# A change to a kernel

A Trainium2 kernel in Tile. Each change is traced through the code before it is run; then its result is given, and at the end why.

## The inputs

From the reference program:

~~~python
D_MODEL = 2048
BATCH = 1
SEQ = 256
DEPTH = 1
MEM_LEN = 256
N_BRANCH = 4
MIX_WIDTH = D_MODEL // 4
NSA_HEAD_DIM = 64
NSA_HEADS = MIX_WIDTH // NSA_HEAD_DIM
NSA_KV_GROUPS = 2
NSA_GQA = NSA_HEADS // NSA_KV_GROUPS
NSA_N_BRANCH = 3
NSA_CMP_LEN = 32
NSA_CMP_STRIDE = 16
NSA_SEL_BLOCK = 64
NSA_N_SEL = 16
NSA_WINDOW = 512
NSA_Q_BLOCK = 128
NSA_FORCE_SCORE = 1e6
HGRN_HEAD_DIM = 128
HGRN_HEADS = MIX_WIDTH // HGRN_HEAD_DIM
HGRN_CHUNK = 64
HGRN_F_MIN = 1e-6
POOL_WINDOWS = (2, 4, 8, 16)
POOL_GROUPS = 4
POOL_GROUP_DIM = MIX_WIDTH // POOL_GROUPS
SG_CHUNK = 128
SG_HEADS = 4
SG_HEAD_DIM = MIX_WIDTH // SG_HEADS
X_HEADS = 4
X_HEAD_DIM = 128
X_WIDTH = X_HEADS * X_HEAD_DIM
D_FF = 5632
CONV_WIDTH = 3
LN_EPS = 1e-5
NEG_INF = -1e30
DEEPNORM_ALPHA = (2 * DEPTH) ** 0.25
DEEPNORM_BETA = (8 * DEPTH) ** -0.25
W_IN_COLS = sum(IN_SPLITS)
kernel_name = 'hybrid_nsa_hgrn2_pool_sgu_deepnorm'
~~~

The reference program's inputs, by name, type and shape:

~~~text
x: float32 [1, 256, 2048]
mem: float32 [1, 256, 2048]
w_in: float32 [1, 2048, 13080]
nsa_cmp_pos: float32 [1, 2, 32, 64]
nsa_cmp_w: float32 [1, 2, 32, 64, 64]
hgrn_lb_logits: float32 [1, 512]
hgrn_norm_g: float32 [1, 512]
pool_w: float32 [1, 4, 128, 128]
pool_scale: float32 [1, 512]
sg_ln_g: float32 [1, 512]
sg_ln_b: float32 [1, 512]
sg_w: float32 [1, 4, 128, 128]
sg_b: float32 [1, 4, 128]
w_branch: float32 [1, 4, 512, 2048]
w_mix_out: float32 [1, 2048, 2048]
ln_mix_g: float32 [1, 2048]
ln_mix_b: float32 [1, 2048]
mem_ln_g: float32 [2048]
mem_ln_b: float32 [2048]
xattn_q: float32 [1, 2048, 512]
xattn_k: float32 [1, 2048, 512]
xattn_v: float32 [1, 2048, 512]
xattn_o: float32 [1, 512, 2048]
ln_x_g: float32 [1, 2048]
ln_x_b: float32 [1, 2048]
ffn_in: float32 [1, 2048, 11264]
ffn_conv_w: float32 [1, 3, 5632]
ffn_conv_b: float32 [1, 5632]
ffn_out: float32 [1, 5632, 2048]
ln_ffn_g: float32 [1, 2048]
ln_ffn_b: float32 [1, 2048]
~~~

## The kernel

This version passes the check below.

~~~python
from contextlib import ExitStack
import numpy as np
import concourse.bass as bass
import concourse.tile as tile
from concourse import mybir
from concourse._compat import with_exitstack
F32 = mybir.dt.float32
F32R = mybir.dt.float32r
AF = mybir.ActivationFunctionType
ALU = mybir.AluOpType
AX = mybir.AxisListType
P = 128
T = 256
D = 2048
FF = 5632
EPS = 1e-5
ALPHA = 2.0 ** 0.25
NEG = -1e32
C_ID = 0
C_D0 = 128
C_D1 = 256
C_DC = 512
C_RM = 544
C_EPS = 545
C_MEMG = 546
C_MEMB = 562
C_MIXG = 578
C_MIXB = 594
C_LXG = 610
C_LXB = 626
C_PSC = 642
C_CW = 646
C_CB = 778
C_POS = 822
C_SEL = 886
C_END = 1014
def PLAN(v0):
    t = [3, 5, 7, 9] + [11, 12] + [13, 13, 14, 15, 15, 15] + [16, 16, 17, 17, 17, 17]
    return {v0 + i: v0 + a for i, a in enumerate(t)}
def PLAN2(v0):
    t = [15, 15, 15, 15, 15, 15, 17, 17, 18, 19, 20, 21]
    return {v0 + 6 + i: v0 + a for i, a in enumerate(t)}
FS = 6
WAIT2 = (5, 5)
LEVELS = (64, 32, 16, 8, 4, 2, 1)
CH_F, CH_Q, CH_I, CH_G = "hf", "hq", "hi", "hg"
@with_exitstack
def trunk_kernel(ctx: ExitStack, tc: tile.TileContext, A, out: bass.AP):
    nc = tc.nc
    ctx.enter_context(tc.manual_schedule())
    p_raw = ctx.enter_context(tc.tile_pool(name="raw", bufs=3))
    p_wh = ctx.enter_context(tc.tile_pool(name="wh", bufs=4))
    p_wl = ctx.enter_context(tc.tile_pool(name="wl", bufs=4))
    p_g = ctx.enter_context(tc.tile_pool(name="g", bufs=32))
    p_h = ctx.enter_context(tc.tile_pool(name="h", bufs=8))
    p_c = ctx.enter_context(tc.tile_pool(name="c", bufs=1))
    p_s = ctx.enter_context(tc.tile_pool(name="s", bufs=8))
    p_mm = ctx.enter_context(tc.tile_pool(name="mm", bufs=4, space=bass.MemoryType.PSUM))
    p_sd = ctx.enter_context(tc.tile_pool(name="sd", bufs=4, space=bass.MemoryType.PSUM))
    uid = [0]
    def nm(s):
        uid[0] += 1
        return f"{s}_{uid[0]}"
    def g_tile(shape, dt=F32, s="g"):
        return p_g.tile(shape, dt, tag="g", name=nm(s))
    def h_tile(shape, dt=F32, s="h"):
        return p_h.tile(shape, dt, tag="h", name=nm(s))
    def s_tile(n, s="s"):
        return p_s.tile([P, n], F32, tag=f"s{n}", name=nm(s))
    def mm_ps(s="mm"):
        return p_mm.tile([P, 512], F32, tag="mm", name=nm(s))
    def sd_ps(s="sd"):
        return p_sd.tile([P, 512], F32, tag="sd", name=nm(s))
    def rf(ap):
        return ap.bitcast(F32)
    V, S, G, PE = nc.vector, nc.scalar, nc.gpsimd, nc.tensor
    def split(h_out, l_out, src):
        S.copy(h_out, src)
        V.tensor_sub(l_out, src, rf(h_out))
    units = A["units"]
    st = {"dma": 0, "prep": 0}
    raws = {}
    preps = {}
    xraw = []
    XT = []
    def issue_x(k0, n):
        r = xraw[k0 // 4]
        nc.sync.dma_start(r[:, k0 % 4:k0 % 4 + n, :], A["xT"][:, k0:k0 + n, :])
    def issue_dma():
        u = st["dma"]
        if u >= len(units):
            return
        src, n = units[u]
        if u < 4:
            xraw.append(g_tile([P, 4, T], s="xtraw"))
        r = p_raw.tile([P, 4, n], F32, tag="raw", name=nm("raw"))
        rr = r.rearrange("p a n -> p (a n)")
        if u == 0:
            issue_x(0, 1)
            for q in range(4):
                nc.sync.dma_start(rr[:, q * n:(q + 1) * n], src[:, q * n:(q + 1) * n])
                if q < 3:
                    issue_x(q + 1, 1)
        else:
            if u < 4:
                issue_x(4 * u, 4)
            nc.sync.dma_start(rr, src)
        raws[u] = r
        st["dma"] += 1
    deep = 290
    spill = {i for i in range(8, deep) if i % 3 == 2}
    plan, plan2 = {}, {}
    def prep_one():
        i = st["prep"]
        u, hh = divmod(i, 2)
        if u >= len(units):
            return
        while st["dma"] <= u:
            issue_dma()
        n = units[u][1]
        r = raws[u]
        if i in spill:
            wh, wl = g_tile([P, 2, n], F32R, s="wh"), g_tile([P, 2, n], F32R, s="wl")
        else:
            wh = p_wh.tile([P, 2, n], F32R, tag="wh", name=nm("wh"))
            wl = p_wl.tile([P, 2, n], F32R, tag="wl", name=nm("wl"))
        if i < 8:
            x2 = g_tile([P, 2, 2, T], F32R, s="xT")
            XT.append(x2)
            step_ = 1 if i < 2 else 2
            for q in range(0, 2, step_):
                split(x2[:, q:q + step_, 0, :], x2[:, q:q + step_, 1, :], xraw[u][:, 2 * hh + q:2 * hh + q + step_, :])
                split(wh[:, q:q + step_, :], wl[:, q:q + step_, :], r[:, 2 * hh + q:2 * hh + q + step_, :])
        else:
            split(wh, wl, r[:, 2 * hh:2 * hh + 2, :])
        preps[i] = (wh, wl)
        st["prep"] += 1
        if hh == 1:
            del raws[u]
            issue_dma()
    cur = [0]
    def next_half(ahead=None):
        i = cur[0]
        cur[0] += 1
        if ahead is None:
            ahead = 4 if 8 <= i < deep - 4 else 2
        prep_to(plan.get(i, i + ahead))
        return preps.pop(i)
    def prep_to(i):
        while st["prep"] <= min(i, 2 * len(units) - 1):
            prep_one()
    active = []
    def step():
        for gen in list(active):
            try:
                next(gen)
            except StopIteration:
                active.remove(gen)
    def drain():
        while active:
            step()
    def tm_half(ps, X, hb, nk, w, t):
        wh, wl = w
        n = wh.shape[2]
        for j in range(2):
            first = hb == 0 and j == 0
            last = hb == nk // 2 - 1 and j == 1
            xh = X[hb][:, j, 0, t * P:(t + 1) * P]
            xl = X[hb][:, j, 1, t * P:(t + 1) * P]
            PE.matmul(ps[:, :n], xh, wh[:, j, :], start=first, stop=False)
            PE.matmul(ps[:, :n], xh, wl[:, j, :], start=False, stop=False)
            PE.matmul(ps[:, :n], xl, wh[:, j, :], start=False, stop=last)
    def skewed(parts, evac, keep=None):
        base = cur[0]
        ws = []
        for t in range(2):
            ps = keep[t] if keep else None
            for k, (X, hb, nk, ev) in enumerate(parts):
                if t == 0:
                    ws.append(next_half())
                if ps is None:
                    ps = mm_ps()
                tm_half(ps, X, hb, nk, ws[k], t)
                if ev is not None:
                    evac(ps, ev, t)
                    ps = None
                if t == 1:
                    prep_to(plan2.get(base + k, base + len(parts) + k))
                step()
    def chunk_tm(X, nk, evac):
        ps = [mm_ps(), mm_ps()]
        for hb in range(nk // 2):
            w = next_half()
            for t in range(2):
                tm_half(ps[t], X, hb, nk, w, t)
            if hb == nk // 2 - 1:
                evac(ps)
            step()
    def chunk_fm(X, nk, evac, alloc=None):
        ps = [(alloc or mm_ps)() for _ in range(4)]
        for hb in range(nk // 2):
            wh, wl = next_half()
            for c in range(4):
                for j in range(2):
                    first = hb == 0 and j == 0
                    last = hb == nk // 2 - 1 and j == 1
                    x2 = X[hb][:, j, :, :].rearrange("p a t -> p (a t)")
                    if first:
                        PE.matmul(ps[c], wh[:, j, c * P:(c + 1) * P], x2, start=True, stop=False)
                    PE.matmul(ps[c][:, :T], wl[:, j, c * P:(c + 1) * P], X[hb][:, j, 0, :], start=False, stop=False)
                    if not first:
                        PE.matmul(ps[c], wh[:, j, c * P:(c + 1) * P], x2, start=False, stop=last)
            if hb == nk // 2 - 1:
                evac(ps)
            step()
    def fm_sum(dst, ps, scale=1.0, shape=None):
        tmp = h_tile([P, T], s="fmt")
        S.activation(tmp, ps[:, T:], AF.Copy, scale=scale)
        src, t2 = ps[:, :T], tmp[:, :]
        if shape is not None:
            src, t2 = shape(src), shape(t2)
        V.scalar_tensor_tensor(dst, src, scale, t2, op0=ALU.mult, op1=ALU.add)
    cst = p_c.tile([P, C_END], F32, tag="cst", name="cst")
    ident = cst[:, C_ID:C_ID + P]
    eps = cst[:, C_EPS:C_EPS + 1]
    def consts():
        while st["dma"] < 4:
            yield
        nc.sync.dma_start(cst, A["cst"])
    def load(name, shape, s, pool=g_tile):
        t_ = pool(shape, s=s)
        G.dma_start(t_, A[name])
        return t_
    def load_row(name, n, s, pool=h_tile):
        t_ = pool([P, n], s=s)
        G.dma_start(t_, A[name].partition_broadcast(P))
        return t_
    BR = {}
    def br_alloc(n):
        BR[n] = [g_tile([P, 2, 2, T], F32R, s=f"br{n}") for _ in range(2)]
    done = set()
    hg = {}
    def hg_f(ps):
        fs = g_tile([P, 2, 512], s="hgf")
        for t in range(2):
            S.activation(fs[:, t, :], ps[t], AF.Sigmoid)
        hg["f"] = fs
    def hg_q(ps):
        hg["qk"] = [g_tile([P, 4, 2, P], s="qk") for _ in range(2)]
        for h in range(4):
            tmp = h_tile([P, T], s="fmt")
            S.copy(tmp, ps[h][:, T:])
            for t in range(2):
                V.tensor_add(hg["qk"][t][:, h, 1, :], ps[h][:, t * P:(t + 1) * P], tmp[:, t * P:(t + 1) * P])
        hg["q_ok"] = True
    def hg_i(ps):
        iv = g_tile([P, 2, 512], s="hgi")
        for t in range(2):
            S.copy(iv[:, t, :], ps[t])
        hg["i"] = iv
    def hg_g(ps):
        sg = g_tile([P, 2, 512], s="hgs")
        ng = load_row("norm_g", 512, "ng")
        for t in range(2):
            S.activation(sg[:, t, :], ps[t], AF.Silu)
            V.tensor_mul(sg[:, t, :], sg[:, t, :], ng)
        hg["sg"] = sg
    def hgrn():
        while st["dma"] < 5:
            yield
        lg = h_tile([P, 512], s="lg")
        nc.sync.dma_start(lg, A["lb_logits"].partition_broadcast(P))
        lbt = h_tile([P, 512], s="lb")
        oml = h_tile([P, 512], s="oml")
        hgm_raw = g_tile([P, 1024], s="hgmr")
        nc.sync.dma_start(hgm_raw, A["hgM"][:, 0:1024])
        hgm_raw2 = h_tile([P, 512], s="hgmr2")
        nc.sync.dma_start(hgm_raw2, A["hgM"][:, 640:1152])
        yield
        V.tensor_sub(lbt, lg, lg)
        S.activation(lbt, lbt, AF.Exp)
        yield
        V.reciprocal(oml, lbt)
        yield
        V.tensor_mul(lbt, lbt, oml)
        V.tensor_sub(lbt, lbt, lbt)
        V.tensor_scalar(oml, lbt, -1.0, 1.0, op0=ALU.mult, op1=ALU.add)
        hgm = g_tile([P, 1024], F32R, s="hgm")
        G.tensor_copy(hgm, hgm_raw)
        hgm2 = h_tile([P, 512], F32R, s="hgm2")
        G.tensor_copy(hgm2, hgm_raw2)
        hmask = load("hgmask", [P, 8, P], "hmask")
        yield
        while "f" not in hg:
            yield
        fs = hg["f"]
        lf = g_tile([P, 2, 512], s="lf")
        for t in range(2):
            f = fs[:, t, :]
            V.tensor_mul(f, f, oml)
            V.tensor_add(f, f, lbt)
            V.tensor_scalar(f, f, 1e-6, None, op0=ALU.max)
            S.activation(lf[:, t, :], f, AF.Ln)
            V.tensor_scalar(f, f, -1.0, 1.0, op0=ALU.mult, op1=ALU.add)
            yield
        lh = g_tile([P, 2, 512], F32R, s="lh")
        ll = g_tile([P, 2, 512], F32R, s="ll")
        for t in range(2):
            split(lh[:, t, :], ll[:, t, :], lf[:, t, :])
            yield
        while "q_ok" not in hg:
            yield
        qk = hg["qk"]
        for t in range(2):
            pt = sd_ps()
            for h in range(4):
                PE.transpose(pt[:, h * P:(h + 1) * P], fs[:, t, h * P:(h + 1) * P], ident)
            S.copy(qk[t][:, :, 0, :], pt.rearrange("p (h t) -> p h t", h=4))
            yield
        at = {}
        xs = {}
        def stage_a(h, t):
            x = g_tile([P, 8, P], s="X")
            for q in range(2):
                pe = sd_ps()
                for k, w in enumerate((lh, ll)):
                    c0 = t * P + q * 512
                    lhsT = w[:, t, h * P:(h + 1) * P]
                    rhs = hgm[:, c0:c0 + 512] if c0 + 512 <= 1024 else hgm2
                    PE.matmul(pe, lhsT, rhs, start=k == 0, stop=k == 1)
                S.activation(x[:, 4 * q:4 * q + 4, :], pe.rearrange("p (l t) -> p l t", l=4), AF.Exp)
            b = qk[t][:, h, :, :]
            ci, l0 = (0, 1) if t == 0 else (7, 0)
            V.tensor_mul(x[:, ci, :], x[:, ci, :], b[:, t, :])
            for n, m in enumerate(LEVELS):
                v = bass.AP(tensor=b.tensor, offset=b.offset, ap=[list(b.ap[0]), [2 * m, P // (2 * m)], [P + m, 2], [1, m]])
                xv = x[:, l0 + n, :].rearrange("p (b two m) -> p b two m", two=2, m=m)
                V.tensor_tensor(xv, xv, v, op=ALU.mult)
            xs[h, t] = (x, ci, l0)
        def stage_b(h, t):
            x, ci, l0 = xs[h, t]
            pm = g_tile([P, 8, P], s="Pm")
            for q in range(2):
                pp = sd_ps()
                for r in range(4):
                    n = 4 * q + r
                    o = pp[:, r * P:(r + 1) * P]
                    if n < 7:
                        PE.matmul(o, x[:, l0 + n, :], x[:, l0 + n, :], start=True, stop=True)
                    else:
                        PE.matmul(o, qk[t][:, h, 0, :], qk[t][:, h, 1, :], start=True, stop=True)
                V.tensor_mul(pm[:, 4 * q:4 * q + 4, :], pp.rearrange("p (l t) -> p l t", l=4), hmask[:, 4 * q:4 * q + 4, :])
            a = h_tile([P, 3, P], s="At") if t == 0 else at[h]
            at[h] = a
            V.tensor_reduce(out=a[:, t, :], in_=pm.rearrange("p l t -> p t l"), axis=AX.X, op=ALU.add)
            if t == 1:
                x0, c0, _ = xs[h, 0]
                pc = sd_ps()
                PE.matmul(pc[:, :P], x0[:, c0, :], x[:, ci, :], start=True, stop=True)
                S.copy(a[:, 2, :], pc[:, :P])
                del xs[h, 0], xs[h, 1]
        ot = [None, None]
        while "i" not in hg or "sg" not in hg:
            yield
        iv, sg = hg["i"], hg["sg"]
        on = g_tile([P, 2, 512], s="hgo")
        hss = s_tile(8, "hss")
        def stage_c(h):
            a = at[h]
            po = sd_ps()
            hs = slice(h * P, (h + 1) * P)
            PE.matmul(po[:, :P], a[:, 0, :], iv[:, 0, hs], start=True, stop=True)
            PE.matmul(po[:, P:2 * P], a[:, 2, :], iv[:, 0, hs], start=True, stop=False)
            PE.matmul(po[:, P:2 * P], a[:, 1, :], iv[:, 1, hs], start=False, stop=True)
            S.copy(on[:, :, hs], po[:, :2 * P].rearrange("p (t c) -> p t c", t=2))
            sq = h_tile([P, 2, P], s="sq")
            for t in range(2):
                S.activation(sq[:, t, :], on[:, t, hs], AF.Square, accum_out=hss[:, 2 * h + t:2 * h + t + 1])
        its = [(h, t) for h in range(4) for t in range(2)]
        for n, (h, t) in enumerate(its):
            stage_a(h, t)
            yield
            stage_b(h, t)
            if n >= 3 and t == 1:
                stage_c(h - 1)
        yield
        yield
        stage_c(3)
        yield
        br_alloc(1)
        hr = s_tile(8, "hr")
        V.tensor_scalar(hr, hss, 1.0 / P, EPS, op0=ALU.mult, op1=ALU.add)
        S.activation(hr, hr, AF.Sqrt)
        V.reciprocal(hr, hr)
        for t in range(2):
            for h in range(4):
                hs = slice(h * P, (h + 1) * P)
                V.scalar_tensor_tensor(on[:, t, hs], on[:, t, hs], hr[:, 2 * h + t:2 * h + t + 1], sg[:, t, hs], op0=ALU.mult, op1=ALU.mult)
        yield
        for t in range(2):
            pt = sd_ps()
            for h in range(4):
                PE.transpose(pt[:, h * P:(h + 1) * P], on[:, t, h * P:(h + 1) * P], ident)
            for q in range(2):
                o = BR[1][q]
                split(o[:, :, 0, t * P:(t + 1) * P], o[:, :, 1, t * P:(t + 1) * P],
                      pt[:, q * 256:(q + 1) * 256].rearrange("p (j t) -> p j t", j=2))
            yield
        done.add(1)
    ns = {}
    def ns_kv(ps):
        kc = h_tile([P, T], s="kc")
        vc = h_tile([P, T], s="vc")
        fm_sum(kc, ps[0])
        fm_sum(vc, ps[1])
        kb = ns["kb"]
        for b in range(2):
            tmp = h_tile([P, T], s="fmt")
            S.copy(tmp, ps[2 + b][:, T:])
            for g in range(2):
                r = slice(64 * g, 64 * g + 64)
                V.tensor_add(kb[r, b, g, :], ps[2 + b][r, :T], tmp[r, :])
        ns["kc"], ns["vc"] = kc, vc
    def ns_q(ps):
        qt = g_tile([P, 4, T], s="nq")
        for j in range(4):
            fm_sum(qt[:, j, :], ps[j], scale=0.125)
        ns["q"] = qt
    def ns_v(ps):
        vp = ns["vp"]
        gs = s_tile(48, "gs")
        for t in range(2):
            pv = ps[t][:, :T].rearrange("p (b g e) -> p b g e", b=2, g=2)
            for g in range(2):
                S.copy(vp[:, t, :, g, 64 * g:64 * g + 64], pv[:, :, g, :])
            S.activation(gs[:, 24 * t:24 * t + 24], ps[t][:, T:T + 24], AF.Sigmoid)
        gv = gs[:, 0:24].rearrange("p (j n g) -> p j n g", j=4, n=3)[:, :, 0, :]
        V.tensor_scalar(gv, gv, cst[:, C_RM:C_RM + 1], None, op0=ALU.mult)
        ns["gs"] = gs
    def nsa_pre():
        ns["kb"] = g_tile([P, 2, 2, T], s="kb")
        G.memset(ns["kb"], 0.0)
        yield
        ns["vp"] = g_tile([P, 2, 2, 2, P], s="vp")
        G.memset(ns["vp"], 0.0)
        ns["kcb"] = p_c.tile([P, 2, 16], F32, tag="kcb", name="kcb")
        G.memset(ns["kcb"], 0.0)
        yield
    def nsa():
        while "kc" not in ns:
            yield
        wts = []
        for i in range(2):
            w = g_tile([P, 8, P], s="wc")
            G.dma_start(w, A["wcmp"][i])
            wts.append(w)
        tbs = []
        for kv, nme in enumerate(("kc", "vc")):
            src = ns[nme]
            tb = h_tile([P, 32, 16], s="tb")
            V.memset(tb[:, :, 15:16], 0.0)
            ov = bass.AP(tensor=src.tensor, offset=src.offset, ap=[list(src.ap[0]), [1, 32], [16, 15]])
            pos = cst[:, C_POS + 32 * kv:C_POS + 32 * kv + 32]
            V.tensor_tensor(tb[:, :, 0:15], ov, pos.unsqueeze(2).to_broadcast([P, 32, 15]), op=ALU.add)
            tbs.append(tb)
        yield
        vcm = load("vcmask", [P, 4, P], "vcm", pool=h_tile)
        css = []
        for kv in range(2):
            pc = sd_ps()
            for i in range(4):
                u = 4 * kv + i
                w = wts[u]
                for l in range(8):
                    tv = tbs[kv][:, 8 * i + l, :]
                    first, last = i == 0 and l == 0, i == 3 and l == 7
                    PE.matmul(pc[:16, :P], tv, w[:, l, :], start=first, stop=last)
                if u + 2 < 8:
                    w = g_tile([P, 8, P], s="wc")
                    G.dma_start(w, A["wcmp"][u + 2])
                    wts.append(w)
                yield
            cs = h_tile([16, P], s="cs")
            S.copy(cs, pc[:16, :P])
            css.append(cs)
        kcs, vcs = css
        yield
        pr_ = sd_ps()
        PE.matmul(pr_[:, :P], cst[:16, C_SEL:C_SEL + P], vcs, start=True, stop=True)
        vcb = h_tile([P, 4, P], s="vcb")
        V.tensor_tensor(vcb, pr_[:, :P].unsqueeze(1).to_broadcast([P, 4, P]), vcm, op=ALU.mult)
        pk = sd_ps()
        PE.transpose(pk[:, :16], kcs, ident[:16, :16])
        kcb = ns["kcb"]
        for g in range(2):
            r = slice(64 * g, 64 * g + 64)
            S.copy(kcb[r, g, 0:15], pk[r, 0:15])
        while "q" not in ns or "gs" not in ns:
            yield
        qt, kb, vp, gs = ns["q"], ns["kb"], ns["vp"], ns["gs"]
        br_alloc(0)
        kbv = kb.rearrange("p b g s -> p (b g) s")
        yield
        pcts = []
        for t in range(2):
            pc = sd_ps()
            for j in range(4):
                PE.matmul(pc[:, 32 * j:32 * j + 32], qt[:, j, t * P:(t + 1) * P], kcb.rearrange("p g c -> p (g c)"), start=True, stop=True)
            sc = h_tile([P, 8, 16], s="sc")
            dc = cst[:, C_DC + 16 * t:C_DC + 16 * t + 16]
            for j in range(4):
                for g in range(2):
                    n = 2 * j + g
                    V.scalar_tensor_tensor(sc[:, n, :], dc, 2.0 ** -(4 * g + j + 1), pc[:, 16 * n:16 * n + 16], op0=ALU.mult, op1=ALU.add)
            mx = s_tile(8, "mx")
            V.tensor_reduce(out=mx, in_=sc, axis=AX.X, op=ALU.max)
            V.tensor_sub(sc, sc, mx.unsqueeze(2).to_broadcast([P, 8, 16]))
            S.activation(sc, sc, AF.Exp)
            sm = s_tile(8, "sm")
            V.tensor_reduce(out=sm, in_=sc[:, :, 0:15], axis=AX.X, op=ALU.add)
            V.reciprocal(sm, sm)
            gv = gs[:, 24 * t:24 * t + 24].rearrange("p (j n g) -> p j n g", j=4, n=3)[:, :, 0, :]
            V.tensor_mul(sm.rearrange("p (j g) -> p j g", j=4), sm.rearrange("p (j g) -> p j g", j=4), gv)
            V.tensor_mul(sc, sc, sm.unsqueeze(2).to_broadcast([P, 8, 16]))
            yield
            pt = sd_ps()
            PE.transpose(pt[:, :P], sc.rearrange("p n c -> p (n c)"), ident)
            pct = h_tile([P, P], s="pct")
            S.copy(pct, pt[:, :P])
            pcts.append(pct)
        pr = {}
        def stage_s(j, t):
            n = P * (t + 1)
            dd = cst[:, C_D0:C_D0 + P] if t == 0 else cst[:, C_D1:C_D1 + T]
            sp = g_tile([P, 4, n], s="S")
            mx = s_tile(4, "mx")
            sm = s_tile(4, "sm4")
            lhsT = qt[:, j, t * P:(t + 1) * P]
            for b in range(2 - (t == 0)):
                ps = sd_ps()
                if t == 0:
                    PE.matmul(ps, lhsT, kbv[:, :, 0:P], start=True, stop=True)
                    for g in range(2):
                        V.scalar_tensor_tensor(sp[:, g::2, :], dd.unsqueeze(1).to_broadcast([P, 2, P]), 2.0 ** -(4 * g + j + 1),
                                               ps.rearrange("p (b g s) -> p b g s", b=2, g=2)[:, :, g, :], op0=ALU.mult, op1=ALU.add)
                else:
                    PE.matmul(ps, lhsT, kb[:, b, :, :].rearrange("p g s -> p (g s)"), start=True, stop=True)
                    for g in range(2):
                        V.scalar_tensor_tensor(sp[:, 2 * b + g, :], dd, 2.0 ** -(4 * g + j + 1), ps[:, g * T:(g + 1) * T], op0=ALU.mult, op1=ALU.add)
            V.tensor_reduce(out=mx, in_=sp, axis=AX.X, op=ALU.max, negate=True)
            for n_ in range(4):
                S.activation(sp[:, n_, :], sp[:, n_, :], AF.Exp, bias=mx[:, n_:n_ + 1], accum_out=sm[:, n_:n_ + 1])
            V.reciprocal(sm, sm)
            c0 = 24 * t + 6 * j + 2
            V.tensor_mul(sm, sm, gs[:, c0:c0 + 4])
            for n_ in range(4):
                V.tensor_scalar(sp[:, n_, :], sp[:, n_, :], sm[:, n_:n_ + 1], None, op0=ALU.mult)
            pr[j, t] = sp
        pts = {}
        def stage_t(j, t):
            sp = pr.pop((j, t))
            pt_s = g_tile([P, t + 1, 4, P], s="PT")
            for k in range(t + 1):
                pt = sd_ps()
                for n_ in range(4):
                    PE.transpose(pt[:, n_ * P:(n_ + 1) * P], sp[:, n_, k * P:(k + 1) * P], ident)
                if k == 0:
                    S.copy(pt_s[:, k, :, :], pt.rearrange("p (n t) -> p n t", n=4))
                else:
                    V.tensor_copy(pt_s[:, k, :, :], pt.rearrange("p (n t) -> p n t", n=4))
            pts[j, t] = pt_s
        def stage_o(j, t):
            pt_s = pts.pop((j, t))
            po = sd_ps()
            k_ = 0
            tot = 4 * (t + 1) + 1
            for k in range(t + 1):
                for n_ in range(4):
                    b, g = divmod(n_, 2)
                    PE.matmul(po[:, :P], vp[:, k, b, g, :], pt_s[:, k, n_, :], start=k_ == 0, stop=False)
                    k_ += 1
            PE.matmul(po[:, :P], vcb[:, j, :], pcts[t], start=False, stop=True)
            o = BR[0][j // 2]
            split(o[:, j % 2, 0, t * P:(t + 1) * P], o[:, j % 2, 1, t * P:(t + 1) * P], po[:, :P])
        its = [(j, t) for t in range(2) for j in range(4)]
        for n in range(len(its) + 3):
            if n >= 3:
                stage_o(*its[n - 3])
            if 2 <= n < len(its) + 2:
                stage_t(*its[n - 2])
            yield
            if n < len(its):
                stage_s(*its[n])
            yield
        done.add(0)
    pl = {}
    def pl_c(ps):
        c = g_tile([P, 2, 512], s="plc")
        for t in range(2):
            S.copy(c[:, t, :], ps[t])
        pl["c"] = c
    def pool_mix():
        bands = []
        for i in range(2):
            b = g_tile([P, 2, 384], s="band")
            G.dma_start(b, A["band"][:, 2 * i:2 * i + 2, :])
            bands.append(b)
        pw = load("pool_w", [P, 4, P], "pw", pool=h_tile)
        while "c" not in pl or 0 not in done:
            yield
        c = pl["c"]
        br_alloc(2)
        yield
        for g in range(4):
            b = bands[g // 2][:, g % 2, :]
            pp = sd_ps()
            gs_ = slice(g * P, (g + 1) * P)
            PE.matmul(pp[:, :T], c[:, 0, gs_], b[:, 0:T], start=True, stop=False)
            PE.matmul(pp[:, P:T], c[:, 1, gs_], b[:, T:T + P], start=False, stop=True)
            pt = h_tile([P, T], s="plp")
            S.copy(pt, pp[:, :T])
            yield
            py = sd_ps()
            PE.matmul(py[:, :T], pw[:, g, :], pt, start=True, stop=True)
            y = h_tile([P, T], s="ply")
            V.tensor_scalar(y, py[:, :T], cst[:, C_PSC + g:C_PSC + g + 1], None, op0=ALU.mult)
            o = BR[2][g // 2]
            split(o[:, g % 2, 0, :], o[:, g % 2, 1, :], y)
            yield
        done.add(2)
    sgs = {}
    def sg_v(ps):
        v = g_tile([P, 2, 512], s="sgv")
        for t in range(2):
            S.activation(v[:, t, :], ps[t], AF.Gelu_apprx_tanh)
        sgs["v"] = v
    def sg_u(ps):
        u = g_tile([P, 4, T], s="sgu")
        for c in range(4):
            fm_sum(u[:, c, :], ps[c])
        S.activation(u, u, AF.Gelu_apprx_tanh)
        sgs["u"] = u
    def sgu():
        while "v" not in sgs or 0 not in done:
            yield
        lng = load_row("sg_ln_g", 512, "slg")
        lnb = load_row("sg_ln_b", 512, "slb")
        wm = load("sg_wT", [P, 4, P], "wm", pool=h_tile)
        G.affine_select(out=wm, in_=wm, pattern=[[0, 4], [1, P]], compare_op=ALU.is_ge, fill=0.0, base=0, channel_multiplier=-1)
        v = sgs["v"]
        yield
        for t in range(2):
            stt = s_tile(6, "st6")
            V.bn_stats(stt, v[:, t, :])
            mv = s_tile(2, "mv")
            V.bn_aggr(mv, stt)
            rs = s_tile(1, "rs")
            S.activation(rs, mv[:, 1:2], AF.Sqrt, bias=eps)
            V.reciprocal(rs, rs)
            V.tensor_scalar(v[:, t, :], v[:, t, :], mv[:, 0:1], rs, op0=ALU.subtract, op1=ALU.mult)
            V.tensor_mul(v[:, t, :], v[:, t, :], lng)
            V.tensor_add(v[:, t, :], v[:, t, :], lnb)
            yield
        sb = h_tile([P, 4, P], s="sb")
        G.dma_start(sb, A["sg_b"].partition_broadcast(P))
        while "u" not in sgs:
            yield
        u = sgs["u"]
        br_alloc(3)
        yield
        for t in range(2):
            pv = sd_ps()
            for g in range(4):
                PE.matmul(pv[:, g * P:(g + 1) * P], v[:, t, g * P:(g + 1) * P], wm[:, g, :], start=True, stop=True)
            tmp = h_tile([P, 4, P], s="vst")
            V.tensor_add(tmp, pv.rearrange("p (g q) -> p g q", g=4), sb)
            V.tensor_mul(tmp, tmp, u[:, :, t * P:(t + 1) * P])
            for q in range(2):
                o = BR[3][q]
                split(o[:, :, 0, t * P:(t + 1) * P], o[:, :, 1, t * P:(t + 1) * P], tmp[:, 2 * q:2 * q + 2, :])
            yield
        done.add(3)
    active.append(consts())
    active.append(hgrn())
    chunk_tm(XT, 16, hg_f)
    chunk_fm(XT, 16, hg_q)
    chunk_tm(XT, 16, hg_i)
    active.append(nsa_pre())
    chunk_tm(XT, 16, hg_g)
    chunk_fm(XT, 16, ns_kv)
    active.append(nsa())
    chunk_tm(XT, 16, ns_v)
    chunk_fm(XT, 16, ns_q)
    chunk_tm(XT, 16, sg_v)
    active.append(sgu())
    chunk_fm(XT, 16, sg_u)
    active.append(pool_mix())
    chunk_tm(XT, 16, pl_c)
    MT = []
    def to_fm(tm, dst):
        for t in range(2):
            pt = sd_ps()
            for k in range(4):
                PE.transpose(pt[:, k * P:(k + 1) * P], tm[:, t, k * P:(k + 1) * P], ident)
            for q in range(2):
                o = dst[q]
                split(o[:, :, 0, t * P:(t + 1) * P], o[:, :, 1, t * P:(t + 1) * P],
                      pt[:, q * 256:(q + 1) * 256].rearrange("p (j t) -> p j t", j=2))
            yield
    def merge(dc, m, k, n):
        sig = g_tile([P, 2, 512], s="sig")
        def ev_gate(ps):
            for t in range(2):
                S.activation(sig[:, t, :], ps[t], AF.Sigmoid)
        def ev_y(ps):
            for t in range(2):
                if k == 0:
                    V.tensor_mul(m[:, t, :], ps[t], sig[:, t, :])
                else:
                    V.tensor_mul(sig[:, t, :], ps[t], sig[:, t, :])
                    V.tensor_add(m[:, t, :], m[:, t, :], sig[:, t, :])
        chunk_tm(XT, 16, ev_gate)
        while n not in done:
            step()
        chunk_tm(BR[n], 4, ev_y)
    for dc in range(4):
        m = g_tile([P, 2, 512], s="m")
        for k, n in enumerate((1, 0, 2, 3)):
            merge(dc, m, k, n)
        dst = [g_tile([P, 2, 2, T], F32R, s="mT") for _ in range(2)]
        MT += dst
        active.append(to_fm(m, dst))
    drain()
    def ln_stats(stt, t):
        mv = s_tile(2, "mv")
        V.bn_aggr(mv, stt[:, t, :, :].rearrange("p a b -> p (a b)"))
        rs = s_tile(1, "rs")
        S.activation(rs, mv[:, 1:2], AF.Sqrt, bias=eps)
        V.reciprocal(rs, rs)
        nmr = s_tile(1, "nmr")
        V.tensor_scalar(nmr, mv[:, 0:1], rs, -1.0, op0=ALU.mult, op1=ALU.mult)
        return rs, nmr, mv
    def fm_ln(z, stt, cg, cb, dst):
        for t in range(2):
            rs, nmr, _ = ln_stats(stt, t)
            S.activation(z[0][:, t, :], z[0][:, t, :], AF.Identity, bias=nmr, scale=rs)
            yield
            for n in range(4):
                if n < 3:
                    S.activation(z[n + 1][:, t, :], z[n + 1][:, t, :], AF.Identity, bias=nmr, scale=rs)
                pt = sd_ps()
                for k in range(4):
                    PE.transpose(pt[:, k * P:(k + 1) * P], z[n][:, t, k * P:(k + 1) * P], ident)
                yield
                affine_split(pt, n, t, cg, cb, dst)
                yield
    def tm_ln(z, stt, t, cg, cb, dst, wait):
        rs, nmr, _ = ln_stats(stt, t)
        def norm(n):
            zz = z[n][:, t, :]
            S.activation(zz, zz, AF.Identity, bias=nmr, scale=rs)
        norm(0)
        for _ in range(wait):
            yield
        for n in range(4):
            if n < 3:
                norm(n + 1)
            pt = sd_ps()
            for k in range(4):
                PE.transpose(pt[:, k * P:(k + 1) * P], z[n][:, t, k * P:(k + 1) * P], ident)
            affine_split(pt, n, t, cg, cb, dst)
            yield
    def affine_split(pt, n, t, cg, cb, dst):
        full = h_tile([P, 4, P], s="lnf")
        for k in range(4):
            c = 4 * n + k
            S.activation(full[:, k, :], pt[:, k * P:(k + 1) * P], AF.Identity, bias=cst[:, cb + c:cb + c + 1], scale=cst[:, cg + c:cg + c + 1])
        for q in range(2):
            o = dst[2 * n + q]
            split(o[:, :, 0, t * P:(t + 1) * P], o[:, :, 1, t * P:(t + 1) * P], full[:, 2 * q:2 * q + 2, :])
    def tm_affine(z, i):
        gg, bb = load_gain(i)
        yield
        for t in range(2):
            for n in range(4):
                h, r = divmod(n, 2)
                zz = z[n][:, t, :]
                G.tensor_mul(zz, zz, gg[h][:, 512 * r:512 * r + 512])
                G.tensor_add(zz, zz, bb[h][:, 512 * r:512 * r + 512])
                yield
    def load_gain(i):
        res = []
        for k in range(2):
            row = []
            for h in range(2):
                t_ = g_tile([P, 1024], s="gain")
                G.dma_start(t_, A["lnv"][2 * i + k, 1024 * h:1024 * h + 1024].partition_broadcast(P))
                row.append(t_)
            res.append(row)
        return res
    def new_x(k, s):
        return [g_tile([P, 2, 2, T], F32R, s=s) for _ in range(k)]
    MEMT = []
    def mem_gen():
        mt = []
        stt = s_tile(48, "stt")
        stv = stt.rearrange("p (t n s) -> p t n s", t=2, n=4)
        for n in range(4):
            t_ = g_tile([P, 2, 512], s="mem")
            G.dma_start(t_, A["memr"][n])
            mt.append(t_)
        yield
        yield
        for n in range(4):
            for t in range(2):
                V.bn_stats(stv[:, t, n, :], mt[n][:, t, :])
            yield
        MEMT.extend(new_x(8, "memT"))
        yield from fm_ln(mt, stv, C_MEMG, C_MEMB, MEMT)
    def residual(z, stv, done_t):
        def ev(ps, n, t):
            V.scalar_tensor_tensor(z[n][:, t, :], z[n][:, t, :], ALPHA, ps, op0=ALU.mult, op1=ALU.add)
            V.bn_stats(stv[:, t, n, :], z[n][:, t, :])
            if n == 3:
                done_t(t)
        return ev
    def residual_chunks(X, nk, z, stv, done_t, skew=4):
        ev = residual(z, stv, done_t)
        nh = nk // 2
        todo = [(n, hb) for n in range(4) for hb in range(nh)]
        ps = None
        for n, hb in todo[:-skew]:
            if hb == 0:
                ps = [mm_ps(), mm_ps()]
            w = next_half()
            for t in range(2):
                tm_half(ps[t], X, hb, nk, w, t)
            if hb == nh - 1:
                for t in range(2):
                    ev(ps[t], n, t)
                ps = None
            step()
        skewed([(X, hb, nk, n if hb == nh - 1 else None) for n, hb in todo[-skew:]], ev, ps)
    def new_stats():
        stt = s_tile(48, "stt")
        return stt.rearrange("p (t n s) -> p t n s", t=2, n=4)
    z = []
    for n in range(4):
        t_ = g_tile([P, 2, 512], s="xr")
        G.dma_start(t_, A["xr"][n])
        z.append(t_)
    active.append(mem_gen())
    stv = new_stats()
    X1 = []
    def ln1(t):
        if t == 0:
            X1.extend(new_x(8, "x1T"))
        active.append(tm_ln(z, stv, t, C_MIXG, C_MIXB, X1, (5, 5)[t]))
    residual_chunks(MT, 16, z, stv, ln1)
    kt = g_tile([P, 4, T], s="kT")
    qx = g_tile([P, 4, T], s="qxT")
    def ev_to(dst):
        def ev(ps):
            for h in range(4):
                fm_sum(dst[:, h, :], ps[h])
        return ev
    def v_half(lo, hi):
        for hb in range(lo, hi):
            w = next_half()
            for t in range(2):
                tm_half(psv[t], MEMT, hb, 16, w, t)
            if hb == 7:
                vx = g_tile([P, 2, 512], s="vx")
                for t in range(2):
                    S.copy(vx[:, t, :], psv[t])
                va["v"] = vx
            step()
    chunk_fm(MEMT, 16, ev_to(kt))
    psv = [sd_ps(), sd_ps()]
    v_half(0, 4)
    drain()
    active.append(tm_affine(z, 0))
    chunk_fm(X1, 16, ev_to(qx))
    va = {}
    OX = new_x(2, "oxT")
    xscale = 128.0 ** -0.5
    def xattn():
        pps = []
        for t in range(2):
            pr = g_tile([P, 4, T], s="xP")
            mx = s_tile(4, "mx")
            sm = s_tile(4, "sm4")
            for q in range(2):
                sp = sd_ps()
                for r in range(2):
                    h = 2 * q + r
                    PE.matmul(sp[:, r * T:(r + 1) * T], qx[:, h, t * P:(t + 1) * P], kt[:, h, :], start=True, stop=True)
                V.tensor_reduce(out=mx[:, 2 * q:2 * q + 2], in_=sp.rearrange("p (r m) -> p r m", r=2), axis=AX.X, op=ALU.max)
                V.tensor_scalar(mx[:, 2 * q:2 * q + 2], mx[:, 2 * q:2 * q + 2], -xscale, None, op0=ALU.mult)
                for r in range(2):
                    h = 2 * q + r
                    S.activation(pr[:, h, :], sp[:, r * T:(r + 1) * T], AF.Exp, bias=mx[:, h:h + 1], scale=xscale, accum_out=sm[:, h:h + 1])
            V.reciprocal(sm, sm)
            for h in range(4):
                V.tensor_scalar(pr[:, h, :], pr[:, h, :], sm[:, h:h + 1], None, op0=ALU.mult)
            pps.append(pr)
            yield
        pvs = []
        for t in range(2):
            pr = pps[t]
            pt_s = g_tile([P, 2, 4, P], s="xPT")
            for k in range(2):
                pt = sd_ps()
                for h in range(4):
                    PE.transpose(pt[:, h * P:(h + 1) * P], pr[:, h, k * P:(k + 1) * P], ident)
                S.copy(pt_s[:, k, :, :], pt.rearrange("p (h t) -> p h t", h=4))
            pvs.append(pt_s)
            yield
        while "v" not in va:
            yield
        vx = va["v"]
        for t in range(2):
            po = sd_ps()
            for h in range(4):
                for k in range(2):
                    PE.matmul(po[:, h * P:(h + 1) * P], vx[:, k, h * P:(h + 1) * P], pvs[t][:, k, h, :], start=k == 0, stop=k == 1)
            for q in range(2):
                o = OX[q]
                split(o[:, :, 0, t * P:(t + 1) * P], o[:, :, 1, t * P:(t + 1) * P],
                      po[:, q * 256:(q + 1) * 256].rearrange("p (j t) -> p j t", j=2))
            yield
    v0 = cur[0]
    o0, f0 = v0 + 4, v0 + 12
    spill.update([o0 + 1, o0 + 3, o0 + 5, o0 + 6, o0 + 7, f0, f0 + 1])
    plan.update(PLAN(v0))
    plan2.update(PLAN2(v0))
    active.append(xattn())
    v_half(4, 8)
    stv2 = new_stats()
    drain()
    X2 = []
    def ln2(t):
        if t == 0:
            X2.extend(new_x(8, "x2T"))
        active.append(tm_ln(z, stv2, t, C_LXG, C_LXB, X2, WAIT2[t]))
    residual_chunks(OX, 4, z, stv2, ln2, skew=6)
    UT = {}
    def ffn_gate(ps, c, gall):
        for k in range(4):
            f = 4 * c + k
            gt = h_tile([P, T + 2], s="gt")
            G.memset(gt[:, 0:2], 0.0)
            fm_sum(gt[:, 2:], ps[k])
            yield
            ac = h_tile([P, T], s="ac")
            cw = C_CW + 3 * f
            V.tensor_scalar(ac, gt[:, 0:T], cst[:, cw:cw + 1], cst[:, C_CB + f:C_CB + f + 1], op0=ALU.mult, op1=ALU.add)
            V.scalar_tensor_tensor(ac, gt[:, 1:T + 1], cst[:, cw + 1:cw + 2], ac, op0=ALU.mult, op1=ALU.add)
            V.scalar_tensor_tensor(ac, gt[:, 2:T + 2], cst[:, cw + 2:cw + 3], ac, op0=ALU.mult, op1=ALU.add)
            S.activation(gall[:, k, :], ac, AF.Silu)
            yield
    def ffn_up(ps, c, gall):
        for k in range(4):
            f = 4 * c + k
            u = h_tile([P, T], s="uf")
            fm_sum(u, ps[k])
            yield
            V.tensor_mul(u, u, gall[:, k, :])
            o = ut(f)
            split(o[:, f % 2, 0, :], o[:, f % 2, 1, :], u)
            yield
    def ut(f):
        if f // 2 not in UT:
            UT[f // 2] = g_tile([P, 2, 2, T], F32R, s="uT")
        return UT[f // 2]
    def ffn(c):
        gall = g_tile([P, 4, T], s="gall")
        chunk_fm(X2, 16, lambda ps: active.append(ffn_gate(ps, c, gall)))
        chunk_fm(X2, 16, lambda ps: active.append(ffn_up(ps, c, gall)), alloc=sd_ps)
    def up_first(up, gall):
        ps = [mm_ps(), mm_ps()]
        skewed([(X2, hb, 16, None) for hb in range(FS)], None, ps)
        for hb in range(FS, 8):
            w = next_half()
            for t in range(2):
                tm_half(ps[t], X2, hb, 16, w, t)
                if hb == 7:
                    S.copy(up[:, t, :], ps[t])
            step()
        def rest():
            yield
            for k in range(4):
                pt = mm_ps()
                for t in range(2):
                    PE.transpose(pt[:, t * P:(t + 1) * P], up[:, t, k * P:(k + 1) * P], ident)
                S.copy(upT[:, k, :], pt[:, :T])
                yield
            while not fin:
                yield
            for k in range(4):
                V.tensor_mul(upT[:, k, :], upT[:, k, :], gall[:, k, :])
                o = ut(k)
                split(o[:, k % 2, 0, :], o[:, k % 2, 1, :], upT[:, k, :])
                yield
        fin = []
        upT = g_tile([P, 4, T], s="upT")
        active.append(rest())
        def gate0(ps):
            def go():
                yield from ffn_gate(ps, 0, gall)
                fin.append(1)
            active.append(go())
        chunk_fm(X2, 16, gate0, alloc=sd_ps)
    up_first(g_tile([P, 2, 512], s="up0"), g_tile([P, 4, T], s="gall"))
    def save():
        yield from tm_affine(z, 1)
        for n in range(4):
            nc.sync.dma_start(A["x2"][n], z[n])
    active.append(save())
    for c in range(1, 11):
        ffn(c)
    z = []
    for n in range(4):
        t_ = g_tile([P, 2, 512], s="xr2")
        G.dma_start(t_, A["x2"][n])
        z.append(t_)
    gain3 = load_gain(2)
    stv3 = new_stats()
    def ln3(t):
        def go():
            rs, nmr, mv = ln_stats(stv3, t)
            for n in range(4):
                h, r = divmod(n, 2)
                zz = z[n][:, t, :]
                gg, bb = (gain3[k][h][:, 512 * r:512 * r + 512] for k in range(2))
                if n == 0:
                    V.scalar_tensor_tensor(zz, zz, mv[:, 0:1], gg, op0=ALU.subtract, op1=ALU.mult)
                    V.scalar_tensor_tensor(zz, zz, rs, bb, op0=ALU.mult, op1=ALU.add)
                else:
                    S.activation(zz, zz, AF.Identity, bias=nmr, scale=rs)
                    e = G if n == 2 else V
                    e.tensor_mul(zz, zz, gg)
                    e.tensor_add(zz, zz, bb)
                nc.sync.dma_start(out[t * P:(t + 1) * P, n * 512:(n + 1) * 512], zz)
                if t == 0:
                    yield
        active.append(go())
    residual_chunks(UT, 44, z, stv3, ln3)
    drain()
def _shape_constants():
    p = np.arange(P)
    s = np.arange(T)
    c = np.zeros((P, C_MEMG), np.float32)
    c[:, C_ID:C_ID + P] = np.eye(P)
    d0 = p[:, None] - s[None, :P]
    c[:, C_D0:C_D0 + P] = np.where(d0 >= 0, -d0, NEG)
    d1 = P + p[:, None] - s[None, :]
    c[:, C_D1:C_D1 + T] = np.where(d1 >= 0, -d1, NEG)
    for t in range(2):
        dc = P * t + p[:, None] - (16 * np.arange(15)[None, :] + 31)
        c[:, C_DC + 16 * t:C_DC + 16 * t + 15] = np.where(dc >= 0, -dc, NEG)
        c[:, C_DC + 16 * t + 15] = NEG
    c[:, C_RM] = p >= 31
    c[:, C_EPS] = EPS
    hm = np.zeros((P, 9, P), np.float32)
    u, t = p[:, None], p[None, :]
    hm[:, 0] = u > t
    hm[:, 8] = u <= t
    mask = np.zeros((P, 8, P), np.float32)
    for n, m in enumerate(LEVELS):
        mid = t // (2 * m) * (2 * m) + m
        right = t >= mid
        hm[:, 1 + n] = np.where(right, (u >= mid) & (u <= t), (u > t) & (u < mid))
        mask[:, n] = (u // (2 * m) == t // (2 * m)) & (u % (2 * m) < m) & (t % (2 * m) >= m)
    mask[:, 7] = u == t
    band = np.zeros((P, 4, 384), np.float32)
    full = np.arange(T)
    for g, w in enumerate((2, 4, 8, 16)):
        src, dst = full[:, None], full[None, :]
        cnt = np.minimum(dst + 1, w).astype(np.float32)
        b = np.where((src <= dst) & (src > dst - w), np.float32(1.0) / cnt, 0.0).astype(np.float32)
        b = b - (src == dst)
        band[:, g, :T] = b[:P, :]
        band[:, g, T:] = b[P:, P:]
    vm = np.zeros((P, 4, P), np.float32)
    for j in range(4):
        for g in range(2):
            r = j * 32 + g * 16
            vm[r:r + 15, j, g * 64:g * 64 + 64] = 1.0
    return c, hm.reshape(P, 1152), mask, band, vm
def _units(w, cols):
    k = w.shape[0]
    return np.ascontiguousarray(w[:, cols].reshape(k // 512, 4, P, -1).transpose(0, 2, 1, 3))
def _layout(i):
    L = {}
    w_in = i["w_in"][0]
    qcols = np.arange(512).reshape(2, 4, 64).transpose(1, 0, 2).reshape(-1)
    kv = 512 + np.arange(768).reshape(6, 128)
    gcols = 1280 + np.arange(24).reshape(2, 4, 3).transpose(1, 2, 0).reshape(-1)
    b0, c0, d0, m0 = 1304, 3352, 3864, 4888
    def blk(o):
        return np.arange(o, o + 512)
    seq = []
    for cols in (blk(b0 + 512), blk(b0), blk(b0 + 1024), blk(b0 + 1536), np.concatenate([kv[0], kv[1], kv[2], kv[4]])):
        seq.append(_units(w_in, cols))
    L["wv"] = _units(w_in, np.concatenate([kv[3], kv[5], gcols])).reshape(4, P, -1)
    for cols in (qcols, blk(d0 + 512), blk(d0), blk(c0)):
        seq.append(_units(w_in, cols))
    wb = i["w_branch"][0]
    arows = np.arange(512).reshape(2, 4, 64).transpose(1, 0, 2).reshape(-1)
    for dc in range(4):
        for n in (1, 0, 2, 3):
            seq.append(_units(w_in, blk(m0 + n * D + dc * 512)))
            w = wb[n][arows] if n == 0 else wb[n]
            seq.append(_units(w, blk(dc * 512)))
    for n in range(4):
        seq.append(_units(i["w_mix_out"][0], blk(n * 512)))
    seq.append(_units(i["xattn_k"][0], blk(0)))
    wv = _units(i["xattn_v"][0], blk(0))
    seq += [wv[:2], _units(i["xattn_q"][0], blk(0)), wv[2:]]
    for n in range(4):
        seq.append(_units(i["xattn_o"][0], blk(n * 512)))
    fi = i["ffn_in"][0]
    for c in range(11):
        pair = [_units(fi, blk(c * 512)), _units(fi, blk(FF + c * 512))]
        seq += pair if c else pair[::-1]
    for n in range(4):
        seq.append(_units(i["ffn_out"][0], blk(n * 512)))
    L["wa"] = np.concatenate(seq, 0).reshape(-1, P, 2048)
    L["xT"] = np.ascontiguousarray(i["x"][0].T.reshape(16, P, T).transpose(1, 0, 2))
    L["xr"] = np.ascontiguousarray(i["x"][0].reshape(2, P, 4, 512).transpose(2, 1, 0, 3))
    L["memr"] = np.ascontiguousarray(i["mem"][0].reshape(2, P, 4, 512).transpose(2, 1, 0, 3))
    cst, hm, mask, band, vm = _shape_constants()
    sel = np.zeros((P, P), np.float32)
    sel[:16] = np.tile(np.eye(16, dtype=np.float32), 8)
    def pv(a):
        return a.reshape(-1, P).T
    cw = i["ffn_conv_w"][0].reshape(3, 44, P).transpose(2, 1, 0).reshape(P, 132)
    pos = i["nsa_cmp_pos"][0]
    pos = np.concatenate([pos, pos], 2).transpose(2, 0, 1).reshape(P, 64)
    L["cst"] = np.ascontiguousarray(np.concatenate([
        cst, pv(i["mem_ln_g"]), pv(i["mem_ln_b"]), pv(i["ln_mix_g"][0]), pv(i["ln_mix_b"][0]), pv(i["ln_x_g"][0]), pv(i["ln_x_b"][0]),
        pv(i["pool_scale"][0]), cw, pv(i["ffn_conv_b"][0]), pos, sel], 1))
    L["hgM"], L["hgmask"], L["band"], L["vcmask"] = hm, mask, band, vm
    wc = i["nsa_cmp_w"][0]
    wblk = np.zeros((2, 32, 2, 64, 2, 64), np.float32)
    wblk[:, :, 0, :, 0, :] = wc
    wblk[:, :, 1, :, 1, :] = wc
    L["wcmp"] = np.ascontiguousarray(wblk.reshape(2, 4, 8, P, P).transpose(0, 1, 3, 2, 4).reshape(8, P, 8, P))
    L["lb_logits"] = i["hgrn_lb_logits"][0]
    L["norm_g"] = i["hgrn_norm_g"][0]
    L["pool_w"] = np.ascontiguousarray(i["pool_w"][0].transpose(1, 0, 2))
    L["sg_ln_g"] = i["sg_ln_g"][0]
    L["sg_ln_b"] = i["sg_ln_b"][0]
    L["sg_wT"] = np.ascontiguousarray(i["sg_w"][0].transpose(2, 0, 1))
    L["sg_b"] = i["sg_b"][0]
    L["lnv"] = np.stack([i["ln_mix_g"][0], i["ln_mix_b"][0], i["ln_x_g"][0], i["ln_x_b"][0], i["ln_ffn_g"][0], i["ln_ffn_b"][0]])
    return {k: np.ascontiguousarray(v) for k, v in L.items()}
def _unit_list(A):
    u = [(A["wa"][k], 512) for k in range(A["wa"].shape[0])]
    return u[:20] + [(A["wv"][k], 280) for k in range(4)] + u[20:]
def kernel(**inputs):
    import concourse.bacc as _bacc
    import concourse.tile as _tile
    from concourse.bass_utils import run_bass_kernel_spmd as _run
    nc = _bacc.Bacc("TRN2", target_bir_lowering=False, num_devices=1)
    lay = _layout({k: np.asarray(v) for k, v in inputs.items()})
    arrays, A = {}, {}
    for name, a in lay.items():
        arrays[f"in_{name}"] = a
        A[name] = nc.dram_tensor(f"in_{name}", a.shape, mybir.dt.from_np(a.dtype), kind="ExternalInput").ap()
    A["units"] = _unit_list(A)
    A["x2"] = nc.dram_tensor("x2_scratch", (4, P, 2, 512), F32, kind="Internal").ap()
    out = nc.dram_tensor("out_0", (T, D), F32, kind="ExternalOutput").ap()
    with _tile.TileContext(nc) as tc:
        trunk_kernel(tc, A, out)
    r = _run(nc, [arrays], core_ids=[0])
    return r.results[0]["out_0"].reshape(1, T, D)
~~~

## The check

Each version is built for the chip and then run in the instruction-level simulator with its race detector on. The run must end, and the outputs must be finite and agree with the reference within bounds. A version can fail by a data race, a semaphore race, a deadlock, NaN or inf, wrong values, a read of memory that it has not written, or a refusal by the build. The simulator fills memory that was never written with NaN and refuses most reads of bytes that still belong to an earlier tile. Tile gives a tile its slot at its first write; tiles of one tag take their slots in the order in which the code first writes them, while other ready work may be reordered; a deadlock over slots is found when the kernel is built.

## Change 1, to the kernel above

~~~diff
--- before.py
+++ after.py
@@ -277,6 +277,8 @@
         hgm_raw2 = h_tile([P, 512], s="hgmr2")
         nc.sync.dma_start(hgm_raw2, A["hgM"][:, 640:1152])
         yield
+        while "q_ok" not in hg:
+            yield
         V.tensor_sub(lbt, lg, lg)
         S.activation(lbt, lbt, AF.Exp)
         yield
@@ -291,8 +293,6 @@
         G.tensor_copy(hgm2, hgm_raw2)
         hmask = load("hgmask", [P, 8, P], "hmask")
         yield
-        while "f" not in hg:
-            yield
         fs = hg["f"]
         lf = g_tile([P, 2, 512], s="lf")
         for t in range(2):
@@ -307,8 +307,6 @@
         ll = g_tile([P, 2, 512], F32R, s="ll")
         for t in range(2):
             split(lh[:, t, :], ll[:, t, :], lf[:, t, :])
-            yield
-        while "q_ok" not in hg:
             yield
         qk = hg["qk"]
         for t in range(2):
@@ -697,39 +695,34 @@
     active.append(pool_mix())
     chunk_tm(XT, 16, pl_c)
     MT = []
-    def to_fm(tm, dst):
-        for t in range(2):
-            pt = sd_ps()
-            for k in range(4):
-                PE.transpose(pt[:, k * P:(k + 1) * P], tm[:, t, k * P:(k + 1) * P], ident)
-            for q in range(2):
-                o = dst[q]
-                split(o[:, :, 0, t * P:(t + 1) * P], o[:, :, 1, t * P:(t + 1) * P],
-                      pt[:, q * 256:(q + 1) * 256].rearrange("p (j t) -> p j t", j=2))
-            yield
-    def merge(dc, m, k, n):
-        sig = g_tile([P, 2, 512], s="sig")
+    def merge(m, dst, k, n):
+        sig = g_tile([P, 4, T], s="sig")
         def ev_gate(ps):
-            for t in range(2):
-                S.activation(sig[:, t, :], ps[t], AF.Sigmoid)
+            for c in range(4):
+                fm_sum(sig[:, c, :], ps[c])
+            S.activation(sig, sig, AF.Sigmoid)
         def ev_y(ps):
-            for t in range(2):
+            for c in range(4):
+                y = h_tile([P, T], s="y")
+                fm_sum(y, ps[c])
                 if k == 0:
-                    V.tensor_mul(m[:, t, :], ps[t], sig[:, t, :])
+                    V.tensor_mul(m[:, c, :], y, sig[:, c, :])
                 else:
-                    V.tensor_mul(sig[:, t, :], ps[t], sig[:, t, :])
-                    V.tensor_add(m[:, t, :], m[:, t, :], sig[:, t, :])
-        chunk_tm(XT, 16, ev_gate)
+                    V.tensor_mul(y, y, sig[:, c, :])
+                    V.tensor_add(m[:, c, :], m[:, c, :], y)
+                if k == 3:
+                    o = dst[c // 2]
+                    split(o[:, c % 2, 0, :], o[:, c % 2, 1, :], m[:, c, :])
+        chunk_fm(XT, 16, ev_gate)
         while n not in done:
             step()
-        chunk_tm(BR[n], 4, ev_y)
+        chunk_fm(BR[n], 4, ev_y, alloc=sd_ps)
     for dc in range(4):
-        m = g_tile([P, 2, 512], s="m")
-        for k, n in enumerate((1, 0, 2, 3)):
-            merge(dc, m, k, n)
+        m = g_tile([P, 4, T], s="m")
         dst = [g_tile([P, 2, 2, T], F32R, s="mT") for _ in range(2)]
         MT += dst
-        active.append(to_fm(m, dst))
+        for k, n in enumerate((1, 0, 2, 3)):
+            merge(m, dst, k, n)
     drain()
     def ln_stats(stt, t):
         mv = s_tile(2, "mv")
~~~

### Trace

1. The hunks, in order.
 - Hunk a (`hgrn`, top): `while "q_ok" not in hg: yield` is placed before `V.tensor_sub(lbt, lg, lg)`. It touches tag `h` (`lg`, `lbt`, `oml`, `hgmr2`, `hgm2`) and tag `g` (`hgmr`, `hgm`, `hmask`).
 - Hunk b: the wait for `"f"` is removed.
 - Hunk c: the later wait for `"q_ok"` is removed.
 - Hunk d: `to_fm` is removed. `merge` now uses `chunk_fm`, with `sig` and `m` as [P,4,T] and a new `h` tile `y`. The gate uses four `mm` banks, and the branch product uses four `sd` banks by `alloc=sd_ps`. At k == 3 the split goes straight into `dst`.

2. Hunks a to c, values. Is `hg["f"]` defined when `fs = hg["f"]` runs? `chunk_tm(XT, 16, hg_f)` precedes `chunk_fm(XT, 16, hg_q)`, and `q_ok` is set at the end of `hg_q`. Both `hg["f"]` and `hg["qk"]` therefore exist. Closed by `hg["q_ok"] = True`.

3. Hunks a to c, lateness. From the step at the end of the hg_q chunk, the generator yields after the exp, after the reciprocal, after the loads, twice for `lf`, twice for the split and twice for the transposes: nine steps. `sg` arrives sixteen steps after that point (chunks hg_i and hg_g, 8 steps each). The loop `while "i" not in hg or "sg" not in hg` is reached before `sg` exists, so stage_a starts when it did before. Closed.

4. Hunks a to c, slots. `lg` and `hgmr2` stay alive through hg_q, whose `fmt` tiles come and go one at a time: at most 2 long-lived tiles plus the temporaries in 8 `h` slots. Later `lbt`, `oml` and `hgm2` join them: five. In tag `g`, `hgm_raw` merely stays in place of `hgm`. Closed.

5. Hunk d, arithmetic. `chunk_fm` takes `wh[:, j, c * P:(c + 1) * P]` as stationary operand and X as moving operand. The output is [feature in block c, token], with the high-part sum in `[:T]` and the low part in `[T:]`. `fm_sum` adds the two. The sigmoid comes after the sum, in place on `sig`. `m[:, c, :]` is written at k == 0 before it is read at k == 1. `dst[c // 2]`, index `c % 2`, holds feature dc*512 + (c//2)*256 + (c%2)*128 + p, which is the order that `tm_half` reads from MT (half-block 2*dc+q, j). VectorE reads only one PSUM operand in `fm_sum`, since `tmp` is in SBUF. The values agree with the removed path.

6. Hunk d, accumulation in a bank. The first matmul, `PE.matmul(ps[c], wh..., x2, start=True, ...)`, covers all 512 columns, so the later `ps[c][:, :T]` matmul adds onto written elements. Each c has its own bank. Closed by that full-width start.

7. Hunk d, the `sd` banks. The pool is `p_sd` with `bufs=4`. In `chunk_fm(BR[n], 4, ev_y, alloc=sd_ps)`, `nk // 2` = 2 half-blocks. Trip hb = 0 writes four sd tiles. `if hb == nk // 2 - 1: evac(ps)` is false at hb = 0, and then `step()` runs with all four tiles still accumulating. Does any generator first-write an `sd` tile in that step? The candidates are nsa, sgu and pool_mix, so their steps must be counted.

8. nsa is appended after ns_kv. Chunk 6 is ns_v, 7 ns_q, 8 sg_v, 9 sg_u, 10 pl_c, and 11 the first gate, each of 8 steps.
 - c6s1: the `tbs` yield.
 - c6s2 to c6s5: kv = 0. c6s6 to c7s1: kv = 1.
 - c7s2: the yield after `css`. c7s3: `kcb`, then the wait for `q`.
 - c7s8: `q` is present, `br_alloc(0)`, yield.
 - c8s1 and c8s2: the two `pcts` yields. c8s3: mid-yield of n = 0.
 - The mid-yield of n falls at step 3 + 2n counted from c8s1, and the end-yield at 4 + 2n. n runs 0 to 10 (`len(its) + 3` = 11), so the last yield is step 24 = c10s8.
 - Step 25 = c11s1: `done.add(0)`.

9. sgu and pool_mix follow nsa in `active`, so both see 0 in `done` at c11s1.
 - sgu: c11s1 loads, s2 and s3 normalise, s4 `br_alloc(3)`, s5 and s6 each use one sd tile, s7 `done.add(3)`. It is finished before the branch product.
 - pool_mix: `pl["c"]` was set in chunk 10. c11s1: `br_alloc(2)`, yield. s2: `pp` of g = 0. s3: `py` of g = 0. In general `pp` falls at s(2+2g) and `py` at s(3+2g). For g = 3, `pp` is at s8 and `py` at s9.

10. The gate chunk supplies only s1 to s8. Branch 1 is already in `done`: hgrn starts its stages at c4s8 and ends about fifteen steps later, in chunk 6. `while n not in done: step()` therefore adds no step. The next step, s9, is the one after hb = 0 of the branch product, and there pool_mix runs `py = sd_ps()` and `PE.matmul(py[:, :T], pw[:, g, :], pt, ...)`.

11. The order on TensorE at that point is: hb = 0 matmuls into four sd tiles, the matmul into `py`, hb = 1 matmuls. `py` is a fifth sd tile and needs a slot. The oldest four are the `ps[c]` tiles; each is released only after `fm_sum` in `ev_y` reads it, and that read needs the hb = 1 matmuls. Those stand behind the `py` matmul. By the Trainium skill's PSUM page, matmuls start and complete in program order, so nothing lets the hb = 1 matmuls overtake once the queue is so ordered. This is a cycle over slots.

12. Could the order be rearranged when the kernel is built? The kernel enters `tc.manual_schedule()`, which points to code order. Printed code also respects this limit elsewhere: `rest()` in `up_first` takes its transposes from `mm_ps` while `gate0` holds four sd tiles, and the generators beside `ffn_up` use no sd tile. The removed `chunk_tm(BR[n], 4, ev_y)` held only two mm tiles and left sd free. How far the builder may move hb = 1 ahead is not printed, so a small doubt remains.

13. Remaining places. `mm` in the gate chunk: the generators use sd only, so four mm tiles close. Tag `h` in `ev_y`: `y` and `fmt` are short-lived beside `pw` and `plp`. `dst` takes its slots at k == 3, so early `tile()` calls hold nothing. Later merges run with no generator left, so only dc = 0, k = 0 meets the cycle.

14. Weighing. Arithmetic, layout and the moved waits hold. The fault met is the fifth `sd` tile at s9, with all four banks held across `step()`. The forecast is a deadlock over PSUM slots, probably reported when the kernel is built.

Verdict before the run: it deadlocks (chance of passing: 7 in 100).

### Result

The version deadlocked.

~~~text
DeadlockException: Deadlock detected!
Tile raw_563_3054 (needed by I-3055, InstDMACopy from kernel.py::107) is waiting for a slot of tag 'raw' of pool 'raw' (bufs=3); all of that tag's slots are held by raw_523_2875, raw_540_2945, raw_558_3012.
Tile sd_536_2935 (needed by I-2936, InstMatmult from kernel.py::622) is waiting for a slot of tag 'sd' of pool 'sd' (bufs=4); all of that tag's slots are held by sd_530_2911, sd_531_2912, sd_532_2913, sd_533_2914.
If the tiles on a line above must be live at the same time, raise bufs= for their tag or give some of them another tag.
  line 1168, in kernel: with _tile.TileContext(nc) as tc:
~~~

## Trying a fix

Trace steps 10 and 11 found it: `sd_536` is `py` of g = 3, and `sd_530` to `sd_533` are the branch product's `ps`. The `raw_563` line is likely a consequence. `drain()` before that chunk finishes `pool_mix` first and keeps `alloc=sd_ps`.

~~~diff
--- before.py
+++ after.py
@@ -715,6 +715,5 @@
                     split(o[:, c % 2, 0, :], o[:, c % 2, 1, :], m[:, c, :])
         chunk_fm(XT, 16, ev_gate)
-        while n not in done:
-            step()
+        drain()
         chunk_fm(BR[n], 4, ev_y, alloc=sd_ps)
     for dc in range(4):
~~~

At the first merge only `pool_mix` should remain: `drain()` gives it step 9, with `py`, and step 10, which ends it. All its waits are met, so `drain()` ends and no generator asks for an `sd` tile while four are held. Branches 0 to 3 are then all done. Slots of tags `h` and `g` gain no new tile. The remaining risk is a second fault hidden in later merges, such as a slot cycle or a wrong layout, which looks small. Chance of passing: 88 in 100.

The patched version passed the check.

The run confirms that the cycle is gone and that no second fault stood behind it in the check; the patched version was not run on a chip. The patch cures the fault for the check and keeps `alloc=sd_ps`. It gives up the overlap of the last two `pool_mix` steps with the first branch product.

## Why change 1 failed

The deciding rule is the check's, together with the code order that `tc.manual_schedule()` keeps on TensorE: a tile gets its slot at its first write, the message shows that this write waits while all slots of the tag are held, and the hb = 1 matmuls needed to free them stand behind it. Tag `sd` has `bufs=4`, and `chunk_fm` calls `step()` with all four still waiting for their second half-block. Before the change, `chunk_tm(BR[n], 4, ev_y)` held two `mm` tiles and no `sd` tile, so the same `py` lines found a free slot.

On a chip. The build stops while the instructions are being ordered, so no program exists and nothing reaches a chip.

The trace in hindsight. The forecast of a deadlock was right. Steps 7 to 11 decided it and hold: four `sd` tiles kept over a `step()`, and `py` of g = 3 on the ninth step. The result settles the doubt of step 12: whatever freedom the builder has to move the second half-block ahead, it did not break the cycle. The trace did not foresee the `raw` wait. The moved waits of steps 2 to 4 remain in the patched version, which passed; no run tested them alone.

To carry over. When a chunk is moved to a PSUM tag that background generators share, count the slots it holds across each `step()`, and count steps to see whether any generator still alive writes, before the chunk's evacuation, a new tile of that tag for which no slot is left.
